# A change to a kernel

A Trainium2 kernel in Tile. Each change is traced through the code before it is run; then its result is given, and at the end why.

## The inputs

From the reference program:

~~~python
D_MODEL = 1024
BATCH = 1
SEQ = 512
DEPTH = 1
POOL_WINDOWS = (2, 4, 8, 16)
POOL_GROUPS = len(POOL_WINDOWS)
POOL_WIDTH = D_MODEL
POOL_GROUP = POOL_WIDTH // POOL_GROUPS
SGU_CHUNK = 128
SGU_WIDTH = D_MODEL
SGU_HEADS = 8
SGU_HEAD_DIM = SGU_WIDTH // SGU_HEADS
N_BRANCHES = 2
IN_WIDTH = POOL_WIDTH + 2 * SGU_WIDTH + N_BRANCHES * D_MODEL
D_FF = 2816
CONV_WIDTH = 3
PLE_DIM = 256
EPS = 1e-6
kernel_name = "hybrid_pool_sgu_convffn_ple"
_drawn_inputs = setup_inputs
def setup_inputs(seed: int = 0) -> dict:
    key = jax.random.key(seed)
    ks = jax.random.split(key, 24)
    f32 = jnp.float32
    L, D = DEPTH, D_MODEL
    def nrm(k, shape, scale):
        return jax.random.normal(k, shape, f32) * scale
    def gain(k, shape):
        return 1.0 + 0.05 * jax.random.normal(k, shape, f32)
    return {
        "x": nrm(ks[0], (BATCH, SEQ, D), 1.0),
        "p": nrm(ks[1], (DEPTH, BATCH, SEQ, PLE_DIM), 1.0),
        "mix_norm": gain(ks[2], (L, D)),
        "w_in": nrm(ks[3], (L, D, IN_WIDTH), D ** -0.5),
        "w_pool": nrm(ks[4], (L, POOL_GROUPS, POOL_GROUP, POOL_GROUP), POOL_GROUP ** -0.5),
        "pool_scale": gain(ks[5], (L, POOL_WIDTH)),
        "sgu_norm": gain(ks[6], (L, SGU_WIDTH)),
        "w_spatial": nrm(ks[7], (L, SGU_HEADS, SGU_CHUNK, SGU_CHUNK), 0.5 * SGU_CHUNK ** -0.5),
        "b_spatial": gain(ks[8], (L, SGU_HEADS, SGU_CHUNK)),
        "w_branch_a": nrm(ks[9], (L, POOL_WIDTH, D), POOL_WIDTH ** -0.5),
        "w_branch_b": nrm(ks[10], (L, SGU_WIDTH, D), SGU_WIDTH ** -0.5),
        "w_out": nrm(ks[11], (L, D, D), D ** -0.5),
        "ffn_norm": gain(ks[12], (L, D)),
        "w_up": nrm(ks[13], (L, D, 2 * D_FF), D ** -0.5),
        "conv_w": nrm(ks[14], (L, CONV_WIDTH, 2 * D_FF), CONV_WIDTH ** -0.5),
        "conv_b": nrm(ks[15], (L, 2 * D_FF), 0.02),
        "w_down": nrm(ks[16], (L, D_FF, D), D_FF ** -0.5),
        "ple_norm": gain(ks[17], (L, D)),
        "w_ple_gate": nrm(ks[18], (L, D, D), D ** -0.5),
        "w_ple": nrm(ks[19], (L, PLE_DIM, D), PLE_DIM ** -0.5),
        "final_norm": gain(ks[20], (D,)),
    }
def setup_inputs(seed=0):
    import zlib
    import numpy as np
    out = dict(_drawn_inputs(seed))
    spreads = {}
    factors = {'sgu_norm': 22.593,
     'b_spatial': 3.796,
     'conv_b': 4.319,
     'ple_norm': 74.622,
     'pool_scale': 4.297,
     'ffn_norm': 3.277}
    for name, (base, spread) in spreads.items():
        noise = np.random.default_rng([zlib.crc32(name.encode()), seed]).standard_normal(out[name].shape)
        drawn = base * np.exp(spread * noise) if base else spread * noise
        out[name] = __import__('jax').numpy.asarray(drawn.astype(out[name].dtype))
    for name, factor in factors.items():
        out[name] = (out[name] * factor).astype(out[name].dtype)
    return out
~~~

## The kernel

This version passes the check below. Lines that stand in the diff are not repeated here, as marked.

~~~python
from contextlib import ExitStack
import concourse.bass as bass
import concourse.tile as tile
from concourse import mybir
from concourse.masks import make_identity
F32 = mybir.dt.float32
F32R = mybir.dt.float32r
AF = mybir.ActivationFunctionType
ALU = mybir.AluOpType
PSUM = bass.MemoryType.PSUM
P = 128
T = 512
H = T // 2
D = 1024
KD = D // P
NT = T // P
FF = 2816
KF = FF // P
HEADS = 8
WINDOWS = (2, 4, 8, 16)
PAD = 16
EPS = 1e-6
# ... lines 23 to 123 stand in the diff
        if scale is None:
            S.copy(b[:, 0, :], src)
            V.tensor_tensor(b[:, 1, :], src, b[:, 0, :].bitcast(F32), op=ALU.subtract)
        else:
# ... lines 128 to 133 stand in the diff
        return pr[:, c + i:c + i + 1]
    ones = const.tile([P, P], F32, name="ones")
    V.memset(ones, 1.0)
    ones_r = const.tile([P, P], F32R, name="ones_r")
    S.copy(ones_r, ones)
    wake = pst.tile([P, P], F32, tag="st", name="wake")
    for _ in range(WAKE):
        PE.matmul(wake, ones, ones, start=True, stop=True)
    ident = const.tile([P, P], F32, name="ident")
    make_identity(nc, ident)
    neghalf = const.tile([P, NT], F32, name="neghalf")
    V.memset(neghalf, -0.5)
    edge = const.tile([P, len(WINDOWS), PAD], F32, name="edge")
    for gi, w in enumerate(WINDOWS):
        for t in range(w - 1):
            G.memset(edge[:, gi, t:t + 1], float(w) / float(t + 1))
    def rstd_of(ss):
        ms = small.tile([P, NT], F32, tag="ms", name="ms")
        V.tensor_scalar(ms, ss, 1.0 / D, EPS, op0=ALU.mult, op1=ALU.add)
        r = small.tile([P, NT], F32, tag="rt", name="rt")
        G.tensor_tensor(r, ms, neghalf, op=ALU.pow)
        return r
    class Norm:
        def __init__(self):
            self.acc = None
        def add(self, x):
            if self.acc is None:
                self.acc = tmp.tile([P, T], F32, tag="acc", name="acc", bufs=2)
                S.activation(self.acc, x, AF.Square)
            else:
                sq = work("sq")
                S.activation(sq, x, AF.Square)
                V.tensor_tensor(self.acc, self.acc, sq, op=ALU.add)
        def token(self):
            ss = pst.tile([P, NT], F32, tag="st", name="ss")
            for b in range(NT):
                PE.matmul(ss[:, b:b + 1], self.acc[:, b * P:(b + 1) * P], ones[:, 0:1], start=True, stop=True)
# ... lines 171 to 327 stand in the diff
        S.activation(cc, z, AF.Identity, scale=col(C_CW, 3 * i + 2), bias=col(C_CB, i))
        V.scalar_tensor_tensor(cc[:, 1:], z[:, :T - 1], col(C_CW, 3 * i + 1), cc[:, 1:],
                               op0=ALU.mult, op1=ALU.add)
        V.scalar_tensor_tensor(cc[:, 2:], z[:, :T - 2], col(C_CW, 3 * i), cc[:, 2:],
                               op0=ALU.mult, op1=ALU.add)
        return cc
    h = []
    for i in range(KF):
        a = conv(2 * i)
        S.activation(a, a, AF.Gelu)
# ... lines 338 to 420 stand in the diff
    a = {k: np.asarray(v) for k, v in i.items()}
# ... lines 422 to 427 stand in the diff
    up = ft(a["w_up"][0])
    cw, cb = a["conv_w"][0], a["conv_b"][0]
    def pairs(z):
        return np.stack([z[:KF], z[KF:]], 1).reshape(z.shape)
    cwt = pairs(cw.T.reshape(2 * KF, P, 3)).transpose(1, 0, 2).reshape(P, -1)
    cbt = pairs(cb.reshape(2 * KF, P)).T
    par = np.concatenate([cols(a["mix_norm"][0]), cols(a["pool_scale"][0]), cols(a["sgu_norm"][0]),
                          cols(a["ffn_norm"][0]), cols(a["ple_norm"][0]), cwt, cbt], 1)
    o = {
        "xT": a["x"][0].T.reshape(KD, P, T),
        "pT": a["p"][0, 0].T.reshape(2, P, T),
# ... lines 439 to 457 stand in the diff
    return {k: np.ascontiguousarray(o[k]) for k in _ORDER}
def kernel(**inputs):
    import concourse.bacc as bacc
    from concourse.bass_utils import run_bass_kernel_spmd
    arrays = _layout(inputs)
    nc = bacc.Bacc("TRN2", target_bir_lowering=False, num_devices=1)
    args = [nc.dram_tensor(f"in_{n}", arrays[n].shape, F32, kind="ExternalInput").ap() for n in _ORDER]
    out = nc.dram_tensor("out", (NT, P, D), F32, kind="ExternalOutput").ap()
    with tile.TileContext(nc) as tc, ExitStack() as ctx:
        trunk(ctx, tc, *args, out)
    r = run_bass_kernel_spmd(nc, [{f"in_{n}": arrays[n] for n in _ORDER}], core_ids=[0])
    return r.results[0]["out"].reshape(1, T, D)
~~~

## The check

Each version is built for the chip and then run in the instruction-level simulator with its race detector on. The run must end, and the outputs must be finite and agree with the reference within bounds. A version can fail by a data race, a semaphore race, a deadlock, NaN or inf, wrong values, a read of memory that it has not written, or a refusal by the build. The simulator fills memory that was never written with NaN and refuses most reads of bytes that still belong to an earlier tile. Tile gives a tile its slot at its first write; tiles of one tag take their slots in the order in which the code first writes them, while other ready work may be reordered; a deadlock over slots is found when the kernel is built. The race detector takes semaphore waits and drains, with what follows from them, as order. Queue order serves between TensorE's matmuls and transposes, except in the row-tile case below; on another engine it does not order a compute instruction's write after an earlier compute instruction's read, whatever the distance. It also counts as data races, when nothing orders them, two engines on one PSUM bank and 32-partition quadrant, reads included; two matmuls from different row tiles of one tiling mode into one bank and quadrant; and two Pool instructions in which different Q7 cores both read or both write the same 16 partitions, the cores being counted from each operand's start partition. A wait on an engine's compute instruction covers its earlier compute instructions. Most reads of SBUF or PSUM bytes last written under another tensor's name are refused, padding included.

## Change 1, to the kernel above

~~~diff
--- before.py
+++ after.py
@@ -23,101 +23,126 @@
 CW = 1024
 AHEAD = 2
 WAKE = 9
+NBLK = 37
+WB = 4
+HK = KD // 2
+LOADS = 4
 C_MIX, C_POOL, C_SGU, C_FFN, C_PLE = (8 * i for i in range(5))
 C_CW = 40
 C_CB = C_CW + 3 * 2 * KF
 NPAR = C_CB + 2 * KF
-def trunk(ctx, tc, xT, pT, wsT, par, bsp, w_p0, w_p1, w_v, w_u, w_ga, w_gb, w_pl,
+def trunk(ctx, tc, xT, pT, wsT, par, bsp, w_u0, w_u1, w_v, w_ga, w_gb, w_p, w_pl,
           w_a, w_b, w_o, w_up, w_dn, w_g, w_ple, gfin, out):
     nc = tc.nc
     const = ctx.enter_context(tc.tile_pool(name="const", bufs=1))
-    wp = ctx.enter_context(tc.tile_pool(name="wp", bufs=3))
-    xp = ctx.enter_context(tc.tile_pool(name="xp", bufs=8))
-    xgp = ctx.enter_context(tc.tile_pool(name="xgp", bufs=8))
-    blk = ctx.enter_context(tc.tile_pool(name="blk", bufs=22))
+    wp = ctx.enter_context(tc.tile_pool(name="wp", bufs=WB))
+    blk = ctx.enter_context(tc.tile_pool(name="blk", bufs=NBLK))
     tmp = ctx.enter_context(tc.tile_pool(name="tmp", bufs=1))
     small = ctx.enter_context(tc.tile_pool(name="small", bufs=2))
-    ps = ctx.enter_context(tc.tile_pool(name="ps", bufs=7, space=PSUM))
     pst = ctx.enter_context(tc.tile_pool(name="pst", bufs=1, space=PSUM))
+    ps = ctx.enter_context(tc.tile_pool(name="ps", bufs=5, space=PSUM))
+    psb = ctx.enter_context(tc.tile_pool(name="psb", bufs=1, space=PSUM))
     V, S, G, PE = nc.vector, nc.scalar, nc.gpsimd, nc.tensor
-    def chunk(src, cols=CW, keep=False, first=False):
-        raw = wp.tile([P, CW], F32, tag="raw", name="raw", bufs=3)
-        pool, th, tl = (blk, "blk", "blk") if keep else (wp, "hi", "lo")
-        hi = pool.tile([P, CW], F32R, tag=th, name="whi")
-        lo = pool.tile([P, CW], F32R, tag=tl, name="wlo")
-        nc.sync.dma_start(raw[:, :cols], src)
+    def block(name, shape=(2, T), dtype=F32):
+        return blk.tile([P, *shape], dtype, tag="blk", name=name)
+    def parts(raw, cols=CW, first=False):
+        hi = wp.tile([P, CW], F32R, tag="hi", name="whi")
+        lo = wp.tile([P, CW], F32R, tag="lo", name="wlo")
         (V.tensor_copy if first else S.copy)(hi[:, :cols], raw[:, :cols])
         V.tensor_tensor(lo[:, :cols], raw[:, :cols], hi[:, :cols].bitcast(F32), op=ALU.subtract)
         return hi, lo
     todo = []
+    loaded = []
     ready = []
+    def load_raw(src):
+        raw = block("raw", (CW,))
+        n = src.shape[-1]
+        nc.sync.dma_start(raw[:, :n], src)
+        return raw
     def plan(src, cols=CW, **kw):
-        todo.append((src, cols, kw))
-    def take(ahead=AHEAD):
-        while todo and len(ready) <= ahead:
-            src, cols, kw = todo.pop(0)
-            ready.append(chunk(src, cols, **kw))
+        got = []
+        todo.append((lambda: got.append(load_raw(src)), lambda: parts(got[0], cols, **kw)))
+    def plan_seven(w):
+        raw = {}
+        def unit(need, dst, kk, add=None):
+            def load():
+                if need:
+                    raw[need, kk] = load_raw(w["abdc".index(need), kk])
+            def cut():
+                t = raw[dst, kk]
+                if add:
+                    V.tensor_tensor(t, t, raw[add, kk], op=ALU.add)
+                return parts(t)
+            todo.append((load, cut))
+        for need, dst, add in (("a", "a", None), ("b", "a", "b"), ("c", "a", "c"), (None, "b", "c"),
+                               ("d", "a", "d"), (None, "d", None), (None, "c", None)):
+            for kk in range(2):
+                unit(need, dst, kk, add)
+    def prepare(loads=LOADS):
+        while todo and len(loaded) < loads:
+            load, cut = todo.pop(0)
+            load()
+            loaded.append(cut)
+        ready.append(loaded.pop(0)())
+    def take(ahead=AHEAD, loads=LOADS):
+        while (todo or loaded) and len(ready) <= ahead:
+            prepare(loads)
         return ready.pop(0)
+    flat = "p k f -> p (k f)"
     for k in range(KD):
-        plan(w_p0[k], 4 * P, first=k > 0)
-    flat = "p k f -> p (k f)"
+        plan(w_u0[k], 4 * P, first=k > 0)
     for f in range(KD - 4):
-        plan(w_p1[f].rearrange(flat))
-    for fh in range(2):
-        for kp in range(KD // 2):
-            plan(w_v[fh, kp].rearrange(flat))
-    for g2 in range(2):
+        plan(w_u1[f].rearrange(flat))
+    plan_seven(w_v)
+    plan_seven(w_ga)
+    plan_seven(w_gb)
+    def plan_map(g2):
         plan(w_pl[g2].rearrange("p g k d -> p (g k d)"))
-    for f in range(KD):
-        plan(w_ga[f].rearrange(flat))
-        plan(w_a[f].rearrange(flat))
-    for f in range(KD):
-        plan(w_u[f].rearrange(flat))
-    for f in range(KD):
-        plan(w_gb[f].rearrange(flat))
-        plan(w_b[f].rearrange(flat))
+    for i in range(KD):
+        plan(w_p[i].rearrange(flat))
+        plan(w_b[i // 4, i % 4].rearrange(flat))
+        if i in (4, 7):
+            plan_map(i // 5)
+    for i in range(KD):
+        plan(w_a[i // 4, i % 4].rearrange(flat))
     for f in range(KD):
         plan(w_o[f].rearrange(flat))
     for i in range(2 * KF):
         plan(w_up[i].rearrange(flat))
     DK = [(k0, min(8, KF - k0)) for k0 in range(0, KF, 8)]
-    for f in range(KD):
+    ORDER = [f for k in range(HK) for f in (k, HK + k)]
+    def plan_down(f, k0, n):
+        plan(w_dn[f, :, k0:k0 + n, :].rearrange(flat), n * P)
+    for f in ORDER[:-2]:
         for k0, n in DK:
-            plan(w_dn[f, :, k0:k0 + n, :].rearrange(flat), n * P)
+            plan_down(f, k0, n)
+    for k0, n in DK:
+        for f in ORDER[-2:]:
+            plan_down(f, k0, n)
     for k in range(2):
         plan(w_ple[k])
-    for k in range(KD):
-        plan(w_g[k], keep=True)
-    def mm3(o, w, a, first, last):
+    plan_seven(w_g)
+    def mm3(o, w, a, first, last, **kw):
         (wh, wl), (ah, al) = w, a
-        PE.matmul(o, wh, ah, start=first, stop=False)
-        PE.matmul(o, wh, al, start=False, stop=False)
-        PE.matmul(o, wl, ah, start=False, stop=last)
+        PE.matmul(o, wh, ah, start=first, stop=False, **kw)
+        PE.matmul(o, wh, al, start=False, stop=False, **kw)
+        PE.matmul(o, wl, ah, start=False, stop=last, **kw)
     def wslice(c, j, n=P):
         return c[0][:, j * n:(j + 1) * n], c[1][:, j * n:(j + 1) * n]
     def act(b, sl=slice(None)):
         return b[:, 0, sl], b[:, 1, sl]
     def work(name):
         return tmp.tile([P, T], F32, tag="work", name=name, bufs=8)
-    def padded(name):
-        t = tmp.tile([P, PAD + T], F32, tag="pad", name=name, bufs=4)
-        G.memset(t[:, :PAD], 0.0)
-        return t
     def bank():
         return ps.tile([P, T], F32, tag="mm", name="mm")
-    def project(chunks, acts):
-        o = bank()
-        n = len(acts)
-        k = 0
-        for c, m in chunks:
-            for j in range(m):
-                mm3(o, wslice(c, j), act(acts[k]), k == 0, k == n - 1)
-                k += 1
+    def proj8(acts, o=None):
+        o = bank() if o is None else o
+        c = take()
+        for k in range(KD):
+            mm3(o, wslice(c, k), act(acts[k]), k == 0, k == KD - 1)
         return o
-    def proj8(acts):
-        return project([(take(), KD)], acts)
     def split(src, scale=None):
-        b = blk.tile([P, 2, T], F32R, tag="blk", name="blk")
+        b = block("blk", (2, T), F32R)
         split_into(b, src, scale)
         return b
     def split_into(b, src, scale=None):
@@ -128,6 +153,8 @@
             S.activation(b[:, 0, :], src, AF.Copy, scale=scale)
             V.scalar_tensor_tensor(b[:, 1, :], src, scale, b[:, 0, :].bitcast(F32),
                                    op0=ALU.mult, op1=ALU.subtract)
+    def later(t, src):
+        V.tensor_copy(t, src)
     pr = const.tile([P, NPAR], F32, name="pr")
     nc.scalar.dma_start(pr[:, :KD], par[:, :KD])
     def col(c, i):
@@ -171,157 +198,275 @@
             return rstd_of(ss)
         def row(self, r):
             rb = pst.tile([P, T], F32, tag="st", name="rb")
-            dh = tmp.tile([P, PAD + T], F32R, tag="pad", name="dh", bufs=4)
-            dl = tmp.tile([P, PAD + T], F32R, tag="pad", name="dl", bufs=4)
+            dh, dl = (tmp.tile([P, T], F32R, tag="work", name=n, bufs=8) for n in ("dh", "dl"))
             for b in range(NT):
                 c = slice(b * P, (b + 1) * P)
                 V.tensor_scalar_mul(dh[:, c], ident, r[:, b:b + 1])
                 V.scalar_tensor_tensor(dl[:, c], ident, r[:, b:b + 1], dh[:, c].bitcast(F32),
                                        op0=ALU.mult, op1=ALU.subtract)
-            PE.matmul(rb, ones_r, dh[:, :T], start=True, stop=False)
-            PE.matmul(rb, ones_r, dl[:, :T], start=False, stop=True)
-            return rb
-        def row_sb(self, r):
-            rb = self.row(r)
+            PE.matmul(rb, ones_r, dh, start=True, stop=False)
+            PE.matmul(rb, ones_r, dl, start=False, stop=True)
             R = tmp.tile([P, T], F32, tag="R", name="R")
             S.copy(R, rb)
             return R
+    seeded = [psb.tile([P, T], F32, tag=f"sd{n}", name="sd") for n in range(2)]
+    def combine(k, s1, s2, E):
+        d = work("d").rearrange("p (a t) -> p a t", a=2)
+        e = work("e").rearrange("p (a t) -> p a t", a=2)
+        E.tensor_tensor(d[:, 0], s1[:, H:], s2[:, H:], op=ALU.subtract)
+        E.tensor_tensor(d[:, 1], d[:, 0], s1[:, :H], op=ALU.subtract)
+        E.tensor_tensor(e[:, 0], s1[:, :H], s1[:, H:], op=ALU.subtract)
+        E.tensor_tensor(e[:, 1], s2[:, :H], d[:, 1], op=ALU.add)
+        o = []
+        for src in (d, e):
+            t = block("cmb", (2, 2, H), F32R)
+            S.copy(t[:, :, 0], src)
+            V.tensor_tensor(t[:, :, 1], src, t[:, :, 0].bitcast(F32), op=ALU.subtract)
+            o.append(t)
+        return o
+    class Operand:
+        def __init__(self, whole, cmb):
+            self.whole, self.cmb = whole, cmb
+        def get(self, c, k, j):
+            if c in ("A11", "A12", "A22"):
+                t, c0 = self.whole[k + (HK if c[2] == "2" else 0)], H if c[1] == "2" else 0
+            else:
+                i = ("D", "S2", "S3", "E").index(c)
+                t, c0 = self.cmb[k][i // 2][:, i % 2], 0
+            return act(t, slice(c0 + j * P, c0 + (j + 1) * P))
+    def seven(op, drain, fill=(), tail=False):
+        fill = list(fill)
+        def product(o, c, first=False):
+            for kk in range(2):
+                w = take()
+                for j in range(2):
+                    for k2 in range(2):
+                        k = 2 * kk + k2
+                        mm3(o[j], op.get(c, k, j), wslice(w, k2, T), first and k == 0, k == HK - 1, skip_group_check=True)
+                if fill:
+                    fill.pop(0)()
+        a, c = [bank() for _ in range(2)], [None] * 2
+        product(a, "A11", first=True)
+        for j in range(2):
+            S.copy(seeded[j], a[j])
+        c = [bank() for _ in range(2)]
+        product(c, "D", first=True)
+        product(seeded, "S2")
+        u = [[work("u") for _ in range(2)] for _ in range(2)]
+        for j in range(2):
+            S.copy(u[0][j], seeded[j])
+        product(seeded, "S3")
+        for j in range(2):
+            S.copy(u[1][j], seeded[j])
+        for j in range(2):
+            V.tensor_tensor(u[1][j], c[j], u[1][j], op=ALU.subtract)
+            drain(1, j, 1, u[1][j], 0)
+        product(seeded, "A22")
+        for j in range(2):
+            drain(1, j, 0, seeded[j], 0)
+        product(a, "A12")
+        for j in range(2):
+            drain(0, j, 0, a[j], 0)
+        if not tail:
+            product(c, "E")
+            for j in range(2):
+                V.tensor_tensor(u[0][j], c[j], u[0][j], op=ALU.subtract)
+                drain(0, j, 1, u[0][j], 0)
+        else:
+            ws = [take() for _ in range(2)]
+            for j, c0, n in ((0, 0, T), (1, 0, H), (1, H, H)):
+                sl = slice(c0, c0 + n)
+                for k in range(HK):
+                    w = [z[:, sl] for z in wslice(ws[k // 2], k % 2, T)]
+                    mm3(c[j][:, sl], op.get("E", k, j), w, False, k == HK - 1, skip_group_check=True)
+                V.tensor_tensor(u[0][j][:, sl], c[j][:, sl], u[0][j][:, sl], op=ALU.subtract)
+                drain(0, j, 1, u[0][j][:, sl], c0)
+        for f in fill:
+            f()
+    def by_token(acts, fh, banks, kps, between=None):
+        for kp in kps:
+            c = take()
+            for b in range(NT):
+                for kk in range(2):
+                    k = 2 * kp + kk
+                    mm3(banks[b], act(acts[k], slice(b * P, (b + 1) * P)), wslice(c, kk, T), k == 0, k == KD - 1)
+    x2 = []
     x = []
     xg = []
     nm = Norm()
-    pool_o = [bank() for _ in range(4)]
+    uo = [bank() for _ in range(4)]
     def load(k):
-        xt = xp.tile([P, T], F32, tag="x", name="x")
-        nc.sync.dma_start(xt, xT[k])
-        x.append(xt)
-    src, cols, kw = todo.pop(0)
-    ready.append(chunk(src, cols, **kw))
+        if k % 2 == 0:
+            x2.append(block("x"))
+        x.append(x2[-1][:, k % 2])
+        nc.sync.dma_start(x[k], xT[k])
+    prepare(1)
     load(0)
     for k in range(KD):
         if k + 1 < KD:
             load(k + 1)
-        xt = x[k]
-        b = xgp.tile([P, 2, T], F32R, tag="xg", name="xg")
-        split_into(b, xt, col(C_MIX, k))
-        c = take(1)
+        b = split(x[k], col(C_MIX, k))
+        c = take(1, 1)
         for f in range(4):
-            mm3(pool_o[f], wslice(c, f), act(b), k == 0, k == KD - 1)
+            mm3(uo[f], wslice(c, f), act(b), k == 0, k == KD - 1)
         if k:
             nm.add(x[k - 1])
         xg.append(b)
     nm.add(x[KD - 1])
     nc.scalar.dma_start(pr[:, KD:], par[:, KD:])
     r_tok = nm.token()
-    pool_o.append(proj8(xg))
-    R = nm.row_sb(r_tok)
-    pool_o.append(proj8(xg))
-    wsm = blk.tile([P, HEADS, P], F32, tag="blk", name="wsm")
-    V.tensor_copy(wsm[:, 0, :1], x[KD - 1][:, :1])
-    nc.scalar.dma_start(wsm, wsT)
-    G.affine_select(wsm, wsm, pattern=[[0, HEADS], [1, P]], compare_op=ALU.is_ge, fill=0.0,
-                    base=0, channel_multiplier=-1)
-    bB = blk.tile([P, HEADS, P], F32, tag="blk", name="bB")
-    V.tensor_copy(bB[:, 0, :1], x[KD - 1][:, :1])
-    nc.scalar.dma_start(bB, bsp.rearrange("(o h) t -> o h t", o=1).to_broadcast([P, HEADS, P]))
-    pooled = []
+    uo.append(proj8(xg))
+    R = nm.row(r_tok)
+    uo.append(proj8(xg, seeded[0]))
+    uo.append(proj8(xg, seeded[1]))
+    uu = [block("u") for _ in range(KD // 2)]
+    cmb = []
+    def half(z, f):
+        return z[f // 2][:, f % 2]
     for f in range(KD):
-        o = pool_o[f] if f < len(pool_o) else proj8(xg)
-        z = padded("z")
-        V.tensor_tensor(z[:, PAD:], o, R, op=ALU.mult)
-        gi = f // 2
-        w = WINDOWS[gi]
-        cur, d = z, 1
-        while d < w:
-            nxt = padded("win")
-            V.tensor_tensor(nxt[:, PAD:], cur[:, PAD:], cur[:, PAD - d:PAD + T - d], op=ALU.add)
-            cur, d = nxt, 2 * d
-        V.tensor_tensor(cur[:, PAD:PAD + w - 1], cur[:, PAD:PAD + w - 1], edge[:, gi, :w - 1], op=ALU.mult)
-        pd = work("pd")
-        V.scalar_tensor_tensor(pd, cur[:, PAD:], 1.0 / w, z[:, PAD:], op0=ALU.mult, op1=ALU.subtract)
-        pooled.append(split(pd))
-    vt = [blk.tile([P, D], F32, tag="blk", name="vt") for _ in range(NT)]
+        o = uo[f] if f < len(uo) else proj8(xg)
+        u = half(uu, f)
+        V.tensor_tensor(u, o, R, op=ALU.mult)
+        S.activation(u, u, AF.Gelu)
+        if f % 2:
+            k = f // 2
+            s = []
+            for i in (k, HK + k):
+                s.append(work("sx"))
+                S.activation(s[-1], x[i], AF.Copy, scale=col(C_MIX, i))
+            cmb.append(combine(k, *s, V))
+    X = Operand(xg, cmb)
+    vt = [block("vt") for _ in range(NT)]
     vss = small.tile([P, 2, NT], F32, tag="vss", name="vss")
-    for fh in range(2):
-        os_ = [bank() for _ in range(NT)]
-        for kp in range(KD // 2):
-            c = take()
-            for b in range(NT):
-                for kk in range(2):
-                    k = 2 * kp + kk
-                    mm3(os_[b], act(xg[k], slice(b * P, (b + 1) * P)), wslice(c, kk, T), k == 0, k == KD - 1)
-        for b in range(NT):
-            vv = vt[b][:, fh * T:(fh + 1) * T]
-            S.activation(vv, os_[b], AF.Gelu, scale=r_tok[:, b:b + 1])
-            sq = work("sqv")
-            S.activation(sq, vv, AF.Square, accum_out=vss[:, fh, b:b + 1])
+    def drain_v(th, j, fh, src, c0):
+        b = 2 * th + j
+        S.activation(vt[b][:, fh], src, AF.Gelu, scale=r_tok[:, b:b + 1])
+        sq = work("sqv")
+        S.activation(sq, vt[b][:, fh], AF.Square, accum_out=vss[:, fh, b:b + 1])
+    seven(X, drain_v)
     vs = small.tile([P, NT], F32, tag="vs", name="vs")
     V.tensor_tensor(vs, vss[:, 0, :], vss[:, 1, :], op=ALU.add)
     rv = rstd_of(vs)
     for b in range(NT):
         V.tensor_scalar_mul(vt[b], vt[b], rv[:, b:b + 1])
+    wsm = block("wsm", (HEADS, P))
+    bB = block("bB", (HEADS, P))
+    for t, src in ((wsm, wsT), (bB, bsp.rearrange("(o h) t -> o h t", o=1).to_broadcast([P, HEADS, P]))):
+        later(t[:, 0, :1], uu[-1][:, 1, :1])
+        nc.scalar.dma_start(t, src)
+    G.affine_select(wsm, wsm, pattern=[[0, HEADS], [1, P]], compare_op=ALU.is_ge, fill=0.0,
+                    base=0, channel_multiplier=-1)
+    def head(f):
+        mx = bank()
+        for n in range(NT):
+            PE.matmul(mx[:, n * P:(n + 1) * P], vt[n].rearrange("p a t -> p (a t)")[:, f * P:(f + 1) * P], wsm[:, f, :],
+                      start=True, stop=True)
+        t_ = work("mx")
+        bb = bB[:, f:f + 1, :].to_broadcast([P, NT, P])
+        by_chunk = "p (n t) -> p n t"
+        V.scalar_tensor_tensor(t_.rearrange(by_chunk, n=NT), mx.rearrange(by_chunk, n=NT), col(C_SGU, f), bb,
+                               op0=ALU.mult, op1=ALU.add)
+        u = half(uu, f)
+        V.tensor_tensor(u, u, t_, op=ALU.mult)
+    def gate(op, fill=()):
+        g = [None] * NT
+        def drain(th, j, fh, src, c0):
+            b = 2 * th + j
+            if g[b] is None:
+                g[b] = block("sg")
+            S.activation(g[b][:, fh], src, AF.Sigmoid, scale=r_tok[:, b:b + 1])
+        seven(op, drain, fill)
+        return g
+    def nothing():
+        pass
+    ga = gate(X, [nothing] * 3 + [(lambda f=f: head(f)) for f in range(HEADS)])
+    gb = gate(X)
+    def pool(f):
+        o = proj8(xg)
+        z = work("z")
+        V.tensor_tensor(z, o, R, op=ALU.mult)
+        gi = f // 2
+        w = WINDOWS[gi]
+        cur, d = z, 1
+        while d < w:
+            nxt = work("win")
+            G.tensor_copy(nxt[:, :d], cur[:, :d])
+            V.tensor_tensor(nxt[:, d:], cur[:, d:], cur[:, :T - d], op=ALU.add)
+            cur, d = nxt, 2 * d
+        V.tensor_tensor(cur[:, :w - 1], cur[:, :w - 1], edge[:, gi, :w - 1], op=ALU.mult)
+        pd = work("pd")
+        V.scalar_tensor_tensor(pd, cur, 1.0 / w, z, op0=ALU.mult, op1=ALU.subtract)
+        return split(pd)
+    su = [split(half(uu, f)) for f in range(KD)]
+    pooled = []
     yp = []
-    for g2 in range(2):
+    def group_maps(g2):
         c = take()
         for gg in range(2):
             g = 2 * g2 + gg
             for dt in range(2):
                 o = bank()
                 for k in range(2):
-                    j = (gg * 2 + k) * 2 + dt
-                    mm3(o, wslice(c, j), act(pooled[2 * g + k]), k == 0, k == 1)
+                    mm3(o, wslice(c, (gg * 2 + k) * 2 + dt), act(pooled[2 * g + k]), k == 0, k == 1)
                 yp.append(split(o, col(C_POOL, 2 * g + dt)))
-    def gate(Rb, acts):
-        o = proj8(acts)
-        gt = work("gt")
-        V.tensor_tensor(gt, o, Rb, op=ALU.mult)
-        S.activation(gt, gt, AF.Sigmoid)
-        return gt
-    A = [blk.tile([P, 2, T], F32, tag="blk", name="A") for _ in range(KD // 2)]
-    for f in range(KD):
-        gt = gate(R, xg)
-        o = proj8(yp)
-        V.tensor_tensor(A[f // 2][:, f % 2, :], o, gt, op=ALU.mult)
-    su = []
-    for f in range(KD):
-        o = proj8(xg)
-        u = work("u")
-        V.tensor_tensor(u, o, R, op=ALU.mult)
-        S.activation(u, u, AF.Gelu)
-        mx = bank()
-        for n in range(NT):
-            PE.matmul(mx[:, n * P:(n + 1) * P], vt[n][:, f * P:(f + 1) * P], wsm[:, f, :], start=True, stop=True)
-        t_ = work("mx")
-        bb = bB[:, f:f + 1, :].to_broadcast([P, NT, P])
-        by_chunk = "p (n t) -> p n t"
-        V.scalar_tensor_tensor(t_.rearrange(by_chunk, n=NT), mx.rearrange(by_chunk, n=NT), col(C_SGU, f), bb,
-                               op0=ALU.mult, op1=ALU.add)
-        V.tensor_tensor(u, u, t_, op=ALU.mult)
-        su.append(split(u))
+    for i in range(KD):
+        pooled.append(pool(i))
+        fh = i // 4
+        if i % 4 == 0:
+            banks = [bank(), bank(), *seeded]
+        by_token(su, fh, banks, [i % 4])
+        if i % 4 == 3:
+            for b in range(NT):
+                V.tensor_tensor(gb[b][:, fh], banks[b], gb[b][:, fh], op=ALU.mult)
+        if i in (4, 7):
+            group_maps(i // 5)
+    for fh in range(2):
+        banks = [bank() for _ in range(NT)] if fh == 0 else [bank(), *seeded, bank()]
+        by_token(yp, fh, banks, range(KD // 2))
+        for b in range(NT):
+            V.tensor_tensor(ga[b][:, fh], banks[b], ga[b][:, fh], op=ALU.mult)
+            V.tensor_tensor(ga[b][:, fh], ga[b][:, fh], gb[b][:, fh], op=ALU.add)
+    x2.clear()
+    x.clear()
+    for k in range(KD):
+        if k % 2 == 0:
+            x2.append(block("x"))
+        x.append(x2[-1][:, k % 2])
+        later(x[k][:, :1], ga[0][:, 0, :1])
+        nc.scalar.dma_start(x[k], xT[k])
     m = []
-    for f in range(KD):
-        gt = gate(R, xg)
-        o = proj8(su)
-        V.tensor_tensor(gt, o, gt, op=ALU.mult)
-        V.tensor_tensor(gt, gt, A[f // 2][:, f % 2, :], op=ALU.add)
-        m.append(split(gt))
+    def turn(fs):
+        for f in fs:
+            tp = bank()
+            for b in range(NT):
+                PE.transpose(tp[:, b * P:(b + 1) * P], ga[b][:, f // 4, f % 4 * P:(f % 4 + 1) * P], ident)
+            m.append(split(tp))
     def residual(f, o, cg, nm=None):
-        xn = x[f]
-        V.tensor_tensor(xn, o, xn, op=ALU.add)
-        b = xgp.tile([P, 2, T], F32R, tag="xg", name="xg")
-        split_into(b, xn, col(cg, f))
+        V.tensor_tensor(x[f], o, x[f], op=ALU.add)
+        b = split(x[f], col(cg, f))
         if nm is not None:
-            nm.add(xn)
+            nm.add(x[f])
         return b
     nm = Norm()
-    xg = [residual(f, proj8(m), C_FFN, nm) for f in range(KD)]
-    def up():
-        return proj8(xg)
-    up_o = [up()]
+    xg = []
+    turn(range(HK))
+    c = [take(), take()]
+    for f in range(2):
+        for k in range(HK):
+            mm3(seeded[f], wslice(c[f], k), act(m[k]), k == 0, False)
+    turn(range(HK, KD))
+    for f in range(2):
+        for k in range(HK, KD):
+            mm3(seeded[f], wslice(c[f], k), act(m[k]), False, k == KD - 1)
+        xg.append(residual(f, seeded[f], C_FFN, nm))
+    for f in range(2, KD):
+        xg.append(residual(f, proj8(m), C_FFN, nm))
+    up_o = [proj8(xg)]
     r_tok = nm.token()
-    up_o.append(up())
-    R = nm.row_sb(r_tok)
+    up_o.append(proj8(xg))
+    R = nm.row(r_tok)
     def conv(i):
-        o = up_o[i] if i < len(up_o) else up()
+        o = up_o[i] if i < len(up_o) else proj8(xg)
         z = work("up")
         V.tensor_tensor(z, o, R, op=ALU.mult)
         cc = work("cc")
@@ -338,83 +483,95 @@
         b = conv(2 * i + 1)
         V.tensor_tensor(a, a, b, op=ALU.mult)
         h.append(split(a))
+    whole = [None] * KD
+    cmb = []
+    def down(fs, then=()):
+        os_ = [bank() for _ in fs]
+        for i, (k0, n) in enumerate(DK):
+            for o in os_:
+                c = take()
+                for k in range(n):
+                    mm3(o, wslice(c, k), act(h[k0 + k]), k0 + k == 0, k0 + k == KF - 1)
+            if i < len(then):
+                then[i]()
+        for f, o in zip(fs, os_):
+            V.tensor_tensor(x[f], o, x[f], op=ALU.add)
+    def operands(k):
+        s = []
+        for i in (k, HK + k):
+            s.append(work("sx"))
+            S.activation(s[-1], x[i], AF.Copy, scale=col(C_PLE, i))
+            whole[i] = split(s[-1])
+        cmb.append(combine(k, *s, V))
+    for f in ORDER[:-2]:
+        down([f])
+    operands(0)
+    down(ORDER[-2:], [lambda: operands(1), lambda: operands(2)])
     pp = []
     for k in range(2):
         pt = work("pt")
+        later(pt[:, :1], x[1][:, :1])
         nc.scalar.dma_start(pt, pT[k])
-        ph, pl = (tmp.tile([P, PAD + T], F32R, tag="pad", name=n, bufs=4)[:, :T] for n in ("ph", "pl"))
-        S.copy(ph, pt)
-        V.tensor_tensor(pl, pt, ph.bitcast(F32), op=ALU.subtract)
-        pp.append((ph, pl))
-    xg2 = []
-    for f in range(KD):
-        ch = [(take(), n) for _, n in DK]
-        xg2.append(residual(f, project(ch, h), C_PLE))
-    ple = [blk.tile([P, D], F32, tag="blk", name="ple") for _ in range(NT)]
+        pp.append(act(split(pt)))
+    gB = block("gB", (D,))
+    later(gB[:, :1], x[1][:, :1])
+    nc.scalar.dma_start(gB, gfin.rearrange("(o f) -> o f", o=1).to_broadcast([P, D]))
+    operands(HK - 1)
+    ple = [block("ple") for _ in range(NT)]
     c = [take() for _ in range(2)]
-    wg = []
     for b in range(NT):
-        wg += [take(), take()]
         for fh in range(2):
             o = bank()
             for k in range(2):
-                pk = [z[:, b * P:(b + 1) * P] for z in pp[k]]
-                mm3(o, pk, wslice(c[k], fh, T), k == 0, k == 1)
-            S.copy(ple[b][:, fh * T:(fh + 1) * T], o)
-    gB = blk.tile([P, D], F32, tag="blk", name="gB")
-    nc.scalar.dma_start(gB, gfin.rearrange("(o f) -> o f", o=1).to_broadcast([P, D]))
+                mm3(o, [z[:, b * P:(b + 1) * P] for z in pp[k]], wslice(c[k], fh, T), k == 0, k == 1)
+            S.copy(ple[b][:, fh], o)
     def rstd_1(sums):
         ms = small.tile([P, 1], F32, tag="fms", name="fms")
         V.tensor_scalar(ms, sums[0], 1.0 / D, EPS, op0=ALU.mult, op1=ALU.add)
         for s in sums[1:]:
             V.scalar_tensor_tensor(ms, s, 1.0 / D, ms, op0=ALU.mult, op1=ALU.add)
-        r = small.tile([P, 1], F32, tag="fr", name="fr", bufs=4)
+        r = small.tile([P, 1], F32, tag="fr", name="fr", bufs=8)
         G.tensor_tensor(r, ms, neghalf[:, :1], op=ALU.pow)
         return r
+    xt = []
+    r_emb = []
     for b in range(NT):
         tok = slice(b * P, (b + 1) * P)
-        last = b == NT - 1
-        if last:
-            groups = [[(bank(), 0)], [(bank()[:, :H], T)], [(bank()[:, :H], T + H)]]
-        else:
-            groups = [[(bank(), 0), (bank(), T)]]
-        xt = []
+        xt.append(block("xt"))
         xss = small.tile([P, 2], F32, tag="xss", name="xss")
         for fh in range(2):
             tp = bank()
             for j in range(4):
                 PE.transpose(tp[:, j * P:(j + 1) * P], x[4 * fh + j][:, tok], ident)
-            t_ = work("xt")
-            S.copy(t_, tp)
-            S.activation(tp, t_, AF.Square, accum_out=xss[:, fh:fh + 1])
-            xt.append(t_)
-        r_emb = rstd_1([xss[:, 0:1], xss[:, 1:2]])
-        fss = small.tile([P, 3], F32, tag="fss", name="fss")
-        n = 0
-        for group in groups:
-            for k in range(KD):
-                for ob, c0 in group:
-                    w = [z[:, c0:c0 + ob.shape[-1]] for z in wg[k]]
-                    mm3(ob, act(xg2[k], tok), w, k == 0, k == KD - 1)
-            for ob, c0 in group:
-                m = ob.shape[-1]
-                pc = ple[b][:, c0:c0 + m]
-                xc = xt[c0 // T][:, c0 % T:c0 % T + m]
-                S.activation(ob, ob, AF.Sigmoid, scale=r_emb)
-                V.tensor_tensor(pc, ob, pc, op=ALU.mult)
-                V.tensor_tensor(xc, xc, pc, op=ALU.add)
-                S.activation(ob, xc, AF.Square, accum_out=fss[:, n:n + 1])
-                V.tensor_tensor(pc, xc, gB[:, c0:c0 + m], op=ALU.mult)
-                n += 1
-        r = rstd_1([fss[:, i:i + 1] for i in range(n)])
-        for c0 in range(0, D, T):
-            ot = ple[b][:, c0:c0 + T]
-            if c0 and last:
-                S.activation(ot, ot, AF.Copy, scale=r)
-            else:
-                V.tensor_scalar_mul(ot, ot, r)
-            nc.sync.dma_start(out[b, :, c0:c0 + T], ot)
-_ORDER = ["xT", "pT", "wsT", "par", "bsp", "w_p0", "w_p1", "w_v", "w_u", "w_ga", "w_gb", "w_pl",
+            S.copy(xt[b][:, fh], tp)
+            S.activation(tp, xt[b][:, fh], AF.Square, accum_out=xss[:, fh:fh + 1])
+        r_emb.append(rstd_1([xss[:, 0:1], xss[:, 1:2]]))
+    fss = [small.tile([P, 3], F32, tag="fss", name="fss", bufs=NT) for _ in range(NT)]
+    seen = [0] * NT
+    done = [0] * NT
+    def drain_g(th, j, fh, src, c0):
+        b = 2 * th + j
+        n = src.shape[-1]
+        pc = ple[b][:, fh, c0:c0 + n]
+        xc = xt[b][:, fh, c0:c0 + n]
+        S.activation(src, src, AF.Sigmoid, scale=r_emb[b])
+        V.tensor_tensor(pc, src, pc, op=ALU.mult)
+        V.tensor_tensor(xc, xc, pc, op=ALU.add)
+        S.activation(src, xc, AF.Square, accum_out=fss[b][:, seen[b]:seen[b] + 1])
+        V.tensor_tensor(pc, xc, gB[:, fh * T + c0:fh * T + c0 + n], op=ALU.mult)
+        seen[b] += 1
+        done[b] += n
+        if done[b] == D:
+            r = rstd_1([fss[b][:, i:i + 1] for i in range(seen[b])])
+            for g in range(2):
+                ot = ple[b][:, g]
+                if g and b == 1:
+                    S.activation(ot, ot, AF.Copy, scale=r)
+                else:
+                    V.tensor_scalar_mul(ot, ot, r)
+                nc.sync.dma_start(out[b, :, g * T:(g + 1) * T], ot)
+    seven(Operand(whole, cmb), drain_g, tail=True)
+_ORDER = ["xT", "pT", "wsT", "par", "bsp", "w_u0", "w_u1", "w_v", "w_ga", "w_gb", "w_p", "w_pl",
           "w_a", "w_b", "w_o", "w_up", "w_dn", "w_g", "w_ple", "gfin"]
 def _layout(i):
     import numpy as np
@@ -422,6 +579,11 @@
     def ft(w):
         K, F = w.shape
         return w.reshape(K // P, P, F // P, P).transpose(2, 1, 0, 3)
+    def th(w):
+        return w.reshape(KD // 2, 2, P, 2, T).transpose(3, 0, 2, 1, 4)
+    def sv(w):
+        z = w.reshape(2, 2, 2, P, 2, T).transpose(0, 4, 1, 3, 2, 5)
+        return z.reshape(4, 2, P, 2 * T)
     def cols(v):
         return v.reshape(-1, P).T
     w_in = a["w_in"][0]
@@ -439,19 +601,19 @@
         "wsT": a["w_spatial"][0].transpose(2, 0, 1),
         "par": par,
         "bsp": a["b_spatial"][0],
-        "w_p0": w_in[:, :T].reshape(KD, P, T),
-        "w_p1": ft(w_in[:, T:D]),
-        "w_u": ft(w_in[:, D:2 * D]),
-        "w_v": w_in[:, 2 * D:3 * D].reshape(KD // 2, 2, P, 2, T).transpose(3, 0, 2, 1, 4),
-        "w_ga": ft(w_in[:, 3 * D:4 * D]),
-        "w_gb": ft(w_in[:, 4 * D:]),
+        "w_u0": w_in[:, D:D + T].reshape(KD, P, T),
+        "w_u1": ft(w_in[:, D + T:2 * D]),
+        "w_v": sv(w_in[:, 2 * D:3 * D]),
+        "w_ga": sv(w_in[:, 3 * D:4 * D]),
+        "w_gb": sv(w_in[:, 4 * D:]),
+        "w_p": ft(w_in[:, :D]),
         "w_pl": a["w_pool"][0].reshape(2, 2, 2, P, 256).transpose(0, 3, 1, 2, 4),
-        "w_a": ft(a["w_branch_a"][0]),
-        "w_b": ft(a["w_branch_b"][0]),
+        "w_a": th(a["w_branch_a"][0]),
+        "w_b": th(a["w_branch_b"][0]),
         "w_o": ft(a["w_out"][0]),
         "w_up": pairs(up),
         "w_dn": ft(a["w_down"][0]),
-        "w_g": a["w_ple_gate"][0].reshape(KD, P, D),
+        "w_g": sv(a["w_ple_gate"][0]),
         "w_ple": a["w_ple"][0].reshape(2, P, D),
         "gfin": a["final_norm"],
     }
~~~

### Trace

1. The diff, in order.
- Pools: `blk` 37 slots of 4 KiB; `hi`/`lo` 4 each; `xp`, `xgp`, `pad` gone; PSUM `pst` 1, `ps` 5, `psb` tags `sd0`, `sd1`.
- `chunk` becomes `load_raw` + `parts`; `plan_seven` cuts combined weights; `prepare`/`take` load 4 ahead.
- Plan order, `mm3` keywords, `split` from `blk`, `later`, `row` via `work`.
- New `combine`, `Operand`, `seven`, `by_token`.
- u comes first, then v, the gates and heads by `seven`, pool interleaved with `w_b`, x loaded again, transposes for `m`.
- Down order, `operands`, `drain_g`, layouts `th`, `sv`.

2. Space in bytes. `blk` 37·4096 = 151552; `wp` 8·4096 = 32768; `work` 8·2048 = 16384; `acc` 4096; `R` 2048: 206848. `const`: three of 512, neghalf about 32, edge 256, `pr` 216·4 = 864: about 2688. `small`: ms, rt, vss, vs, fms, xss two each, fr 8, fss 4, at 32 B: 768. Sum 210304 against about 208 KiB. PSUM: 1+5+2 = 8 banks. Both fit.

3. Is the seven-product algebra right? `sv` gives index 0=W11, 1=W12, 2=W21, 3=W22; with `"abdc"`, a=W11, b=W12, d=W21, c=W22. The units cut a, a+b, a+b+c, b+c, a+b+c+d, d, c, and the products take A11, D, S2, S3, A22, A12, E. `combine`: D=A21−A22, S2=D−A11, S3=A11−A21, E=A12+S2.
- u1 = A11a + S2(a+b+c) + S3(b+c) = A21a − A22(a+b+c).
- c−u1 = D(a+b) − u1 = A21b + A22c = C22, drained as (1,j,1).
- u1 + A22(a+b+c+d) = A21a + A22d = C21.
- a bank: A11a + A12d = C11.
- D(a+b) + Ec − u0 = A11b + A12c = C12, drained as (0,j,1).
All four agree. `b += c` is cut after `a += b`, so a got the original b; the unit order settles it.

4. Does `Operand.get` pick the right bytes? The last digit "2" adds HK, the first digit "2" adds H tokens. For combined ones `cmb[k][i // 2][:, i % 2]` is [P, hi/lo, H]; i=0..3 give d0, d1, e0, e1, matching D, S2, S3, E. k = 2kk+k2 matches `sv`'s (kk, P, k2, T).

5. Seeded accumulation: `S.copy(seeded[j], a[j])`, then matmuls with `start=False`. The Trainium skill's PSUM page says ScalarE writes leave the has_written bits alone, so the bits must already be set. Before the first `seven`, `proj8(xg, seeded[0])` and `proj8(xg, seeded[1])` write all 512 columns with start on k==0. Later users of these banks also cover 512 columns. No other tile shares those banks, so nothing clears the bits. S2 adds onto the copy. Banks `a` and `c` stay held with their bits set, so A12 and E add.
In the tail, `c[j][:, sl]` is written with `False` for start, so the halves do not clear each other.

6. PSUM slots. In `seven`: a 2, c 2, and one for `mx` in a fill: 5. Fills run twice per product: three `nothing`, then eight heads from D's second call to A12's first. `ws` takes are two. The `uo` list: 4+1 banks, two seeded; f=7 comes after uo[0] was read. The `w_b` loop holds two banks plus one in `pool` or `group_maps`. In the second `w_a` round the first banks are freed by their multiply. No wait cycle.

7. `hi`/`lo`, 4 slots: ready holds 3 before a pop. With two held (`c = [take(), take()]`) the peak is 1 held + 3 ready = 4, then 2+2. The following take comes after the last reads of the held pair in code order. Closed.

8. `blk` peaks, 37 slots. Within `seven`, raws reach 8 at take 5 (unit 10 loads d1) and b goes after cut 8, take 6.
- v at take 5: xg 8, uu 4, cmb 8, raws 8 = 28.
- ga at take 5: xg 8, uu 4, cmb 8, vt 4, wsm, bB = 26, + 8 = 34. `sg` starts after S3 (take 8): 26+4 gates+4 raws = 34.
- pool i=4: xg 8, ga 4, gb 4, su 8, pooled 5, raws 4 = 33; after by_token frees two su, four yp bring at most 35.
- Up, last trip: h 21, xg 8, x 4 = 33, and 3 carried raws + 1 new = 37. Is this one too many? The cut frees one raw: 36; h[21] then makes 37, and xg's last reader stands before it. It fits exactly.
- Down: h 22, x 4, operands(0) 4, raws 4 = 34. With all h live, operands(1) and (2) would exceed 37, but the last pair runs by `for k0, n in DK: for f in ORDER[-2:]`, so h[0..7] has no later reader when `then[0]` writes, and h[8..15] none at `then[1]`.
- End: whole 8, cmb 8, gB 1, ple 4, xt 4, raws 8 = 33.

9. Plan against take order. `w_p[i]`, `w_b`, map at 4 and 7 match `pool`, `by_token`, `group_maps(i // 5)`. Map 0 at i=4 needs pooled 0..3, present. The last `w_dn` pair is planned chunk-major and consumed chunk-major. `w_ple` precedes `w_g`.

10. `work`, 8 slots: `seven` holds u 4 plus one mx or sqv; combine takes sx 2, d, e; pool z, cur, nxt, pd. fr has 8: four r_emb stay, the other four come in `drain_g`. rt: r_tok and rv take the two; the third comes after gb.

11. Pool without padding: `G.tensor_copy(nxt[:, :d], cur[:, :d])` plus the V add from d covers every column, and prefix sums then get w/(t+1) from `edge`. Every read byte has a writer. G and V touch disjoint columns, and Tile orders the following reads.

12. The x reload: a fresh `block("x")`, column touched by `later`, then a DMA over the full half. Both halves are filled. `turn` transposes `ga[b][:, f // 4, ...]`, feature f of token block b, into `tp`'s columns b·P. Right.

13. `drain_g`: b=1 collects A12 plus two halves, 3 columns of fss; the others 2. `done[b] == D` fires once per b. `V.tensor_tensor(u, c, u)` has one PSUM input, legal. After `S.copy(seeded[j], a[j])` the seeded and a banks are overwritten only by their final drains.

14. Numbers: the combinations keep hi/lo splits from fp32 sums and the three-term product; cancellation costs a few bits at most. ple_norm near 75 enlarges the gate's argument error only to around 1e-4. The builder's handling of `skip_group_check` is not visible.

15. The riskiest access is the `start=False` accumulation onto `S.copy(seeded[j], a[j])`; the start=True `proj8(xg, seeded[...])` calls close it. The next is the exact 37 of 37 `blk` slots, closed by xg's last read preceding h[21]. No fault was found, so the version is expected to pass, with slot pressure and tolerance as the remaining doubt.

Verdict before the run: it passes the check (chance of passing: 85 in 100).

### Result

The version passed the check. It also gave the right result on a Trainium2 chip.

## Why change 1 passed

A near version deadlocked:

~~~text
DeadlockException: Deadlock detected!
Tile blk_5056 (needed by I-5057, InstTensorCopy from kernel.py::150) is waiting for a slot of tag 'blk' (without tag= or offset=, a tile's tag is its name) of pool 'blk' (bufs=34); all of that tag's slots are held by blk_3006, blk_3085, blk_3164, blk_3243, blk_3322, blk_3401, blk_3480, blk_3559, blk_3638, blk_3717, blk_3796, blk_3875, blk_3954, blk_4033, blk_4112, blk_4191, blk_4270, blk_4349, blk_4428, blk_4507, blk_4586, blk_4665, blk_4671, blk_4677, blk_4857, blk_4862, blk_5051, cmb_4871, cmb_4874, gB_4680, x_2521, x_2526, x_2531, x_2536.
[cut]
~~~

From that version to this one (the hunks that bear on the fault; 2 others are left out):

~~~diff
--- before.py
+++ after.py
@@ -24,5 +24,5 @@
 AHEAD = 2
 WAKE = 9
-NBLK = 34
+NBLK = 37
 WB = 4
 HK = KD // 2
@@ -484,22 +484,15 @@
         V.tensor_tensor(a, a, b, op=ALU.mult)
         h.append(split(a))
-    pp = []
-    for k in range(2):
-        pt = work("pt")
-        later(pt[:, :1], h[0][:, 0, :1].bitcast(F32))
-        nc.scalar.dma_start(pt, pT[k])
-        pp.append(act(split(pt)))
-    gB = block("gB", (D,))
-    later(gB[:, :1], h[0][:, 0, :1].bitcast(F32))
-    nc.scalar.dma_start(gB, gfin.rearrange("(o f) -> o f", o=1).to_broadcast([P, D]))
     whole = [None] * KD
     cmb = []
-    def down(fs):
+    def down(fs, then=()):
         os_ = [bank() for _ in fs]
-        for k0, n in DK:
+        for i, (k0, n) in enumerate(DK):
             for o in os_:
                 c = take()
                 for k in range(n):
                     mm3(o, wslice(c, k), act(h[k0 + k]), k0 + k == 0, k0 + k == KF - 1)
+            if i < len(then):
+                then[i]()
         for f, o in zip(fs, os_):
             V.tensor_tensor(x[f], o, x[f], op=ALU.add)
@@ -513,7 +506,15 @@
     for f in ORDER[:-2]:
         down([f])
-        if f >= HK:
-            operands(f - HK)
-    down(ORDER[-2:])
+    operands(0)
+    down(ORDER[-2:], [lambda: operands(1), lambda: operands(2)])
+    pp = []
+    for k in range(2):
+        pt = work("pt")
+        later(pt[:, :1], x[1][:, :1])
+        nc.scalar.dma_start(pt, pT[k])
+        pp.append(act(split(pt)))
+    gB = block("gB", (D,))
+    later(gB[:, :1], x[1][:, :1])
+    nc.scalar.dma_start(gB, gfin.rearrange("(o f) -> o f", o=1).to_broadcast([P, D]))
     operands(HK - 1)
     ple = [block("ple") for _ in range(NT)]
~~~

The place most likely to break is the `blk` pool around `operands`, because `split` and `combine` take four slots while all 22 `h` tiles are held.

In the near version `operands(f - HK)` ran inside `for f in ORDER[:-2]`. The message's 34 holders are 22 `h` splits, 4 `x`, 2 `pp` splits, `gB`, and 5 from operands: `blk_4857`, `blk_4862`, two `cmb`, `blk_5051`. The waiter `blk_5056` is then the second `whole` of `operands(1)`. No raw is listed. The already loaded weights had likely drained by then. Later raws of the same tag queue behind `blk_5056`, while `h` is freed only by matmuls needing those raws.

Here only `operands(0)` meets all of `h`: 22+4+4 = 30, or 34 with four raws, against `NBLK = 37`. `operands(1)` and `operands(2)` are `then[0]` and `then[1]` of `down(ORDER[-2:], ...)`, whose chunk-major takes have finished with `h[0..7]`, then `h[8..15]`. `pp`, `gB` and `operands(HK - 1)` come afterwards. Three more slots alone would not do: the old placement reaches 22+4+2+1+12 = 41 at `operands(2)` (not run).

The rule: tiles of one tag get slots in first-write order, as the check states, and a slot frees only after its tile's last access, read or write. The chip run was also right.

The trace in hindsight. The forecast was right. Step 8 decided it: all `h` live with `operands(0)` makes 34, and the chunk-major last pair releases `h` before `operands(1)` and `operands(2)`. Its end row leaves out the moment `xt[3]` is written while `x` is still held: `whole` 8, `cmb` 8, `gB` 1, `ple` 4, `xt` 4, `x` 4 and 5 raws give 34, still under 37. The full 37 that step 15 ranks as a risk is only the look-ahead filling up; the near version got past that loop with 34. Step 14's error size was an estimate, and its `skip_group_check` doubt rested on unseen builder behaviour; the pass shows that the error stays within the bounds for these inputs and that the build accepts the keyword; it does not confirm the size of 1e-4.

To carry over. When prefetched weights share a pool tag with long-lived activations, count the slots at each new write in code order, and check that none waits on tiles whose last readers need weights loaded later under that same tag.
